# A change to a kernel

A Trainium2 kernel in raw Bass. Each change is traced through the code before it is run; then its result is given, and at the end why.

## The inputs

From the reference program:

~~~python
D_MODEL = 1024
BATCH = 1
SEQ = 256
DEPTH = 4
N_MIXERS = 3
RET_HEADS = 4
RET_DK = D_MODEL // RET_HEADS
RET_DV = 2 * RET_DK
RET_CHUNK = 128
GN_EPS = 1e-5
LRU_WIDTH = (5 * D_MODEL) // 4
LRU_BLOCKS = 10
LRU_BLOCK_DIM = LRU_WIDTH // LRU_BLOCKS
CONV_WIDTH = 4
LRU_C = 8.0
MLA_HEADS = 8
MLA_NOPE = 128
MLA_ROPE = 64
MLA_V = 128
MLA_Q_RANK = 384
MLA_KV_RANK = 256
ATTN_BLOCK = 128
D_FF = 4 * D_MODEL
ROPE_BASE = 10000.0
LN_EPS = 1e-5
RMS_EPS = 1e-6
ALPHA = (2.0 * DEPTH) ** 0.25
BETA = (8.0 * DEPTH) ** -0.25
N_RET = (DEPTH + 2) // 3
N_LRU = (DEPTH + 1) // 3
N_MLA = DEPTH // 3
DEPTH_2 = 1
GRID_W = 64
DILATED_GROUPS = ((128, 1), (512, 4), (2048, 16))
N_GROUPS_A = len(DILATED_GROUPS)
HEADS_PER_GROUP_A = 8
HEAD_DIM_A = 64
N_HEADS_A = N_GROUPS_A * HEADS_PER_GROUP_A
GROUP_WIDTH_A = HEADS_PER_GROUP_A * HEAD_DIM_A
A_QKV_WIDTH = 3 * N_HEADS_A * HEAD_DIM_A
BAND_BLK = 64
N_HEADS_B = 8
N_KV_B = 2
GQA_GROUP_B = N_HEADS_B // N_KV_B
HEAD_DIM_B = 128
def setup_inputs(seed=0):
    out = dict(first_inputs(seed))
    for name, value in second_inputs(seed + 1).items():
        if name != "x":
            out[name + "_2"] = value
    return out
def setup_inputs(seed=0):
    import zlib
    import numpy as np
    out = dict(_drawn_inputs(seed))
    spreads = {}
    factors = {'ret_gn_g': 8.0,
     'lru_conv_b': 8.0,
     'lru_b_a': 8.0,
     'lru_b_x': 8.0,
     'mla_q_norm': 8.0,
     'mla_kv_norm': 8.0,
     'mla_w_uq': 3.061,
     'mix_norm_2': 6.994,
     'b_gate_2': 8.0,
     'q_norm_2': 8.0,
     'k_norm_2': 8.0,
     'ffn2_norm_2': 2.87}
    for name, (base, spread) in spreads.items():
        noise = np.random.default_rng([zlib.crc32(name.encode()), seed]).standard_normal(out[name].shape)
        drawn = base * np.exp(spread * noise) if base else spread * noise
        out[name] = __import__('jax').numpy.asarray(drawn.astype(out[name].dtype))
    for name, factor in factors.items():
        out[name] = (out[name] * factor).astype(out[name].dtype)
    return out
~~~

## The kernel

This version passes the check below. Parts that the changes do not touch are left out, as marked.

~~~python
from contextlib import ExitStack
import numpy as np
import concourse.bass as bass
from concourse import mybir
from concourse.alu_op_type import AluOpType as ALU
F32 = mybir.dt.float32
F32R = mybir.dt.float32r
I32 = mybir.dt.int32
ACT = mybir.ActivationFunctionType
AX_X = mybir.AxisListType.X
P = 128
D = 1024
S = 256
TT = S // P
KD = D // P
RET_ORDER = ("v0", "q0", "q1", "k0", "k1", "g0", "v1", "v2", "g1", "o0", "v3", "g2", "o1", "g3", "o2", "o3")
DEPTH = 4
# ... lines 18 to 22 left out
MLA_H, MLA_Q, MLA_KV, MLA_ROPE = 8, 384, 256, 64
# ... lines 24 to 28 left out
A_G, A_H, A_HD = 3, 8, 64
# ... lines 30 to 35 left out
C_ID = 0
C_RT = C_ID + P
C_AX = C_RT + P
C_INV = C_AX + 2 * TT * 64
C_KEEP = C_INV + 2
# ... lines 41 to 57 left out
    for layer in range(DEPTH):
# ... lines 59 to 74 left out
def program(nc, x, positions, slabs, consts, vecs1, vecs2, gains, qk_gain, rel_bias, out):
    WIDTH, FIRST = slab_widths()
# ... lines 77 to 79 left out
    with ctx:
        def sb(name, shape, dt=F32, where=ctx):
            return where.enter_context(nc.sbuf_tensor(name, shape, dt))
# ... lines 83 to 90 left out
        cst = sb("cst", [P, C_KEEP])
# ... lines 92 to 97 left out
        mv = sb("mv", [P, TT, 2])
# ... lines 99 to 111 left out
        ar = ExitStack()
# ... lines 113 to 123 left out
        ar = ExitStack()
# ... lines 125 to 142 left out
        ar = ExitStack()
# ... lines 144 to 148 left out
        ar = ExitStack()
# ... lines 150 to 157 left out
        ar.close()
        ar = ExitStack()
        m_qn = sb("m_qn", [P, MLA_H, S], F32, ar)
        m_qr = sb("m_qr", [P, MLA_H // 2, S], F32, ar)
        m_kn = sb("m_kn", [P, MLA_H, S], F32, ar)
        m_kr = sb("m_kr", [P, 2, S], F32, ar)
        m_v = sb("m_v", [P, TT, MLA_H * P], F32, ar)
        er = ExitStack()
        m_c = sb("m_c", [P, TT, 704], F32, er)
        m_kp = sb("m_kp", [P, TT, P], F32, er)
        m_junk = sb("m_junk", [P, MLA_Q], F32, er)
        m_ss = sb("m_ss", [P, TT, 2], F32, er)
        m_rs = sb("m_rs", [P, TT, 2], F32, er)
        m_cv = sb("m_cv", [P, 5, S], F32, er)
        m_chi = sb("m_chi", [P, 5, S], F32R, er)
        m_clo = sb("m_clo", [P, 5, S], F32R, er)
        m_x = sb("m_x", [P, 2, S], F32, er)
        m_xc = sb("m_xc", [P, 2, S], F32, er)
        m_xs = sb("m_xs", [P, 2, S], F32, er)
        er.close()
        m_p = [sb(f"m_p{i}", [P, 384], F32, ar) for i in range(2)]
        m_pt = [sb(f"m_pt{i}", [P, 384], F32, ar) for i in range(2)]
        m_nm = sb("m_nm", [P, 2, 2], F32, ar)
        m_sum = sb("m_sum", [P, 2, 2], F32, ar)
        m_rec = sb("m_rec", [P, 2, 2], F32, ar)
        mo_hi = sb("mo_hi", [P, MLA_H, S], F32R, ar)
        mo_lo = sb("mo_lo", [P, MLA_H, S], F32R, ar)
        ar.close()
        one.close()
        two = ExitStack()
        ar = ExitStack()
        g_first = sb("g_first", [P, D], F32, ar)
        ar.close()
        oa_hi = sb("oa_hi", [P, 4, S], F32R, two)
        oa_lo = sb("oa_lo", [P, 4, S], F32R, two)
        ar = ExitStack()
        a_qk = [sb("a_qk0", [P, 4 * A_G, S], F32, ar)]
        ar.close()
        ar = ExitStack()
# ... lines 197 to 199 left out
        ar = ExitStack()
# ... lines 201 to 205 left out
        ar = ExitStack()
# ... lines 207 to 215 left out
        ar = ExitStack()
# ... lines 217 to 219 left out
        er = ExitStack()
# ... lines 221 to 249 left out
        slab_used = sem("slab_used")
        bank_full = [sem(f"bank_full{i}") for i in range(4)]
# ... lines 252 to 305 left out
        qr_done = sem("qr_done")
# ... lines 307 to 325 left out
        mrg_lo_ready = sem("mrg_lo_ready")
        out_stored = sem("out_stored")
# ... lines 328 to 333 stand in the diff
        def take(*key, slot=None, times=1):
            if slot is None:
                slot = turn_of[0] % 4
                turn_of[0] += 1
            ticket[key] = (slot, uses[slot])
            uses[slot] += times
# ... lines 340 to 348 left out
        for layer in range(DEPTH):
# ... lines 350 to 389 left out
            else:
                for s in range(2):
                    for t in range(TT):
                        take("c", s, t)
# ... lines 394 to 414 stand in the diff
            take_transposes(2 * layer + 1)
# ... lines 416 to 419 left out
            take("ffn", 0, slot, slot=slot, times=FFN_B)
# ... lines 421 to 431 stand in the diff
                    take("as", hd + 1, g)
            if hd in BESIDE_A:
                take(*BESIDE_A[hd][0])
            for g in range(A_G):
# ... lines 436 to 444 left out
        for hd in range(B_H):
# ... lines 446 to 459 left out
        def psum(*key):
            return bank[ticket[key][0]]
        def full(*key):
            slot, n = ticket[key]
            return bank_full[slot], n + 1
        def read(*key):
            slot, n = ticket[key]
            return bank_read[slot], n + 1
        def read_sem(*key):
            return bank_read[ticket[key][0]]
        released = {}
# ... lines 471 to 481 left out
        for layer in range(DEPTH):
            g0 = FIRST["mix", layer]
            if layer % 3 == 0:
                for i in range(4):
                    released[ret_slab(layer, "qk"[i // 2] + str(i % 2))] = full("qk", layer, 2 * i + 1)
                    released[ret_slab(layer, f"g{i}")] = full("g", layer, 2 * i + 1)
                    released[ret_slab(layer, f"v{i}")] = full("v", layer, i, 1)
                by_down([ret_slab(layer, f"o{i}") for i in range(4)], 2 * layer)
            elif layer % 3 == 1:
                for i in range(5):
                    released[g0 + i + (i > 2)] = full("lin", 2 * i + 1)
                released[g0 + 3] = full("ri", LRU_N - 1)
                by_down([g0 + 6 + i for i in range(3)], 2 * layer)
# ... lines 495 to 501 stand in the diff
            for b in range(MLP_B):
                s1, n1 = full("mlp", layer, 1)
                released[g0 if b == 0 else g0 + 2 * b - 1] = (s1, n1 + b)
                released[g0 + 2 + 2 * b if b < MLP_B - 1 else g0 + 2 * MLP_B - 1] = \
                    (down_done, (MLP_B - 1) * layer + b + 1) if b < MLP_B - 1 \
                    else (acc_full, 2 * acc_number(2 * layer + 1) + 2)
        for f in range(2):
            g0 = FIRST["ffn", f]
# ... lines 510 to 515 left out
        g0 = FIRST["hybrid"]
# ... lines 517 to 528 left out
        N_LN = 2 * DEPTH
# ... lines 530 to 532 left out
        def normed_count(n, t):
            if n in (N_LN - 1, N_LN):
                return 2 * (N_LN - 1) + 2 * t + (n - N_LN + 1) + 1
            return 2 * n + t + 1
        AFTER_NORM = {}
        for layer in range(DEPTH):
            AFTER_NORM[2 * layer] = FIRST["mlp", layer]
            AFTER_NORM[2 * layer + 1] = FIRST["mix", layer + 1] if layer + 1 < DEPTH else FIRST["ffn", 0]
        AFTER_NORM.update({N_LN: None, N_LN + 1: FIRST["hybrid"], N_LN + 2: FIRST["ffn", 1], N_LN + 3: N_SLABS})
        HALVED = {}
        for f in range(2):
# ... lines 544 to 551 stand in the diff
        def gains_count(n):
            return 32 * (n + 1) if n < N_LN - 1 else 32 * N_LN + 16 if n == N_LN - 1 else 32 * N_LN + 16 * (n - N_LN + 1)
        block = ctx.enter_context(nc.Block())
        @block.sync
        def _(sp):
# ... lines 557 to 561 left out
            sp.dma_start(cst[:, :], consts[:, 0:C_KEEP]).then_inc(ident_loaded, 16)
# ... lines 563 to 591 left out
        def _(pool):
# ... lines 593 to 598 left out
            for n in range(N_NORMS):
# ... lines 600 to 617 left out
                if n == N_LN + 2:
                    pool.wait_ge(bias_stored, 16)
                    for hd in range(A_H):
                        if hd == 0:
                            pool.wait_ge(ht_hi_ready, 4 * (N_LN + 2))
                        if hd >= 2:
                            pool.wait_ge(*read("as", hd - 2, A_G - 1))
# ... lines 625 to 627 left out
                for g in BEFORE_NORM.get(n, []) + [AFTER_NORM[n]]:
# ... lines 629 to 638 left out
                    nc.gpsimd.tensor_tensor(w_lo[slot][:, half:], raw[slot][:, half:],
                                            w_hi[slot][:, half:].bitcast(F32), ALU.subtract).then_inc(lo_ready, 1)
        @block.tensor
        def _(pe):
            down_count = [0]
            def wait_free(*key):
                slot, n = ticket[key]
                if n > 0:
                    pe.wait_ge(bank_read[slot], n)
            def need(g):
                pe.wait_ge(lo_ready, g + 1)
# ... lines 650 to 653 left out
            def up_pair(key, g, offsets, kn, kstep, xhi, xlo, i0=0):
                s = g % 2
                wait_free(*key)
                for j, off in enumerate(offsets):
                    for k in range(kn):
                        if xhi is ht_hi:
                            need_ht(k)
                        a = k * kstep + off
                        m = up(psum(*key)[:, j * S:(j + 1) * S], w_hi[s][:, a:a + P], w_lo[s][:, a:a + P],
                               xhi[:, i0 + k, :], xlo[:, i0 + k, :], k == 0, k == kn - 1)
                m.then_inc(bank_full[ticket[key][0]], 1)
            def tokens(key, g, t, width, kn, kstep, off, xhi, xlo, i0=0):
                s = g % 2
                wait_free(*key)
                o = psum(*key)[:, 0:width]
                c = slice(t * P, (t + 1) * P)
                for k in range(kn):
                    if xhi is ht_hi:
                        need_ht(k, [t])
                    a = k * kstep + off
                    nc.tensor.matmul(o, xhi[:, i0 + k, c], w_hi[s][:, a:a + width], start=k == 0, stop=False)
                    nc.tensor.matmul(o, xhi[:, i0 + k, c], w_lo[s][:, a:a + width], start=False, stop=False)
                    m = nc.tensor.matmul(o, xlo[:, i0 + k, c], w_hi[s][:, a:a + width], start=False,
                                         stop=k == kn - 1)
                m.then_inc(bank_full[ticket[key][0]], 1)
# ... lines 679 to 697 left out
            def down_end(n, first, done, a, b, a_ahead=0, b_ahead=None):
                ga, kna, ahi, alo, ia, a_ready = a
                gb, knb, bhi, blo, ib, b_ready = b
                if b_ahead is None:
                    b_ahead = knb // 2
                a_ready()
                if first:
                    acc_free(n, 0)
                part(0, ga, ahi, alo, ia, range(kna), first)
                if first:
                    acc_free(n, 1)
                if a_ahead:
                    m = part(1, ga, ahi, alo, ia, range(a_ahead), first)
                    if a_ahead == kna:
                        m.then_inc(done, 1)
                b_ready()
                part(0, gb, bhi, blo, ib, range(knb), last=True, halves=(0,)).then_inc(acc_half, 1)
                part(0, gb, bhi, blo, ib, range(knb), last=True, halves=(1,)).then_inc(acc_full, 1)
                if a_ahead < kna:
                    part(1, ga, ahi, alo, ia, range(a_ahead, kna), first and a_ahead == 0).then_inc(done, 1)
                part(1, gb, bhi, blo, ib, range(knb), last=True, halves=(0,)).then_inc(acc_half, 1)
                n = N_LN if n == N_LN - 1 else n
                if n not in TR_AFTER:
                    part(1, gb, bhi, blo, ib, range(knb), last=True, halves=(1,)).then_inc(acc_full, 1)
                    return
                if b_ahead < knb:
                    part(1, gb, bhi, blo, ib, range(b_ahead), halves=(1,))
                    transposes(n, 0)
                    part(1, gb, bhi, blo, ib, range(b_ahead, knb), last=True, halves=(1,)).then_inc(acc_full, 1)
                else:
                    part(1, gb, bhi, blo, ib, range(knb), last=True, halves=(1,)).then_inc(acc_full, 1)
                    transposes(n, 0)
                transposes(n, 1)
            def transposes(n, t):
                source = h if n is None or n < N_LN else hn
                tr = 0 if n is None else TR_AFTER[n]
                for half in range(2):
# ... lines 735 to 742 left out
                    m.then_inc(bank_full[ticket[key][0]], 1)
# ... lines 744 to 750 left out
            def retention(layer):
# ... lines 752 to 764 left out
                def score(hd):
# ... lines 766 to 772 left out
                    m.then_inc(bank_full[ticket[key][0]], 1)
                def scores_values(hd):
                    pe.wait_ge(*read("sc", layer, hd))
                    for t in range(TT):
# ... lines 777 to 783 left out
                        m.then_inc(bank_full[ticket[key][0]], 1)
                def rows_transposed(hd):
                    for t in range(TT):
# ... lines 787 to 792 left out
                        m.then_inc(bank_full[ticket[key][0]], 1)
# ... lines 794 to 826 left out
            def lru(layer):
# ... lines 828 to 837 left out
                for n in range(LRU_N):
# ... lines 839 to 845 left out
                    m.then_inc(bank_full[ticket[key][0]], 1)
# ... lines 847 to 855 left out
            def mla(layer):
# ... lines 857 to 864 left out
                for i in range(3):
# ... lines 866 to 872 left out
                    m.then_inc(bank_full[ticket[key][0]], 1)
                key = ("rot", 0)
                wait_free(*key)
                pe.wait_ge(*read("ct", 2))
# ... lines 877 to 904 stand in the diff
                        m = nc.tensor.matmul(dst, m_qr[:, hd // 2, q0:q0 + P], m_kr[:, hd % 2, 0:keys],
                                             start=False, stop=True)
# ... lines 907 to 920 stand in the diff
                    for i in range(3):
                        m = nc.tensor.transpose(psum(*key)[:, i * P:(i + 1) * P],
                                                m_p[hd % 2][:, i * P:(i + 1) * P], ident)
# ... lines 924 to 929 stand in the diff
                    ob = psum("mo", hd // 2)
                    nc.tensor.matmul(ob[:, o:o + S], m_v[:, 0, hd * P:(hd + 1) * P], pt[:, 0:S],
                                     start=True, stop=False)
                    m = nc.tensor.matmul(ob[:, o + P:o + S], m_v[:, 1, hd * P:(hd + 1) * P], pt[:, S:S + P],
                                         start=False, stop=True)
                    if hd % 2 == 1:
                        m.then_inc(bank_full[ticket["mo", hd // 2][0]], 1)
                def heads_ready(i):
                    need(g0 + 5 + i)
                    for p in range(2):
                        pe.wait_ge(*read("mo", 2 * i + p))
                down_end(2 * layer, True, slab_used, *((g0 + 5 + i, 4, mo_hi, mo_lo, 4 * i, lambda i=i: heads_ready(i))
                                                       for i in range(2)))
            def mlp(layer):
                g0 = FIRST["mlp", layer]
                n0 = ticket["mlp", layer, 0][1]
                n1 = ticket["mlp", layer, 1][1]
                par = g0 % 2
                def hidden(b, count, slot):
                    pe.wait_ge(lo_ready, count)
                    for i, n in ((0, n0), (1, n1)):
# ... lines 951 to 958 left out
                        m.then_inc(bank_full[i], 1)
# ... lines 960 to 976 left out
            def ffn(f):
# ... lines 978 to 981 left out
                def hidden(b, count, slot):
                    pe.wait_ge(lo_half, b + (FFN_B * f + 1))
                    for i, n in ((0, n0), (1, n1)):
# ... lines 985 to 994 left out
                        m.then_inc(bank_full[i], 1)
# ... lines 996 to 1013 left out
            def hybrid():
# ... lines 1015 to 1020 left out
                def values_a(i, t):
                    need(g0 + AV_SLAB[i])
                    tokens(("av", i, t), g0 + AV_SLAB[i], t, 512, KD, 512, 0, ht_hi, ht_lo)
                def rows_b(s, t):
                    need(g0 + 9 + s)
                    tokens(("b", s, t), g0 + 9 + s, t, 512, KD, 512, 0, ht_hi, ht_lo)
                def gates(i):
                    need(g0 + 12 + i // 2)
                    c = i % 2 * 256
                    up_pair(("gt", i), g0 + 12 + i // 2, (c, c + P), KD, 512, ht_hi, ht_lo)
                def beside(hd, i):
                    if hd in BESIDE_A:
                        kind, *which = BESIDE_A[hd][i]
# ... lines 1034 to 1042 stand in the diff
                    r = slice(64 * (hd % 2), 64 * (hd % 2) + 64)
                    if hd == 4:
                        for u in range(6):
                            pe.wait_ge(*read("aq", 1, u))
                    for g in range(A_G):
# ... lines 1048 to 1050 left out
                        for t in range(TT):
                            m = nc.tensor.matmul(psum(*key)[:, t * S:(t + 1) * S],
                                                 a_qk[hd // 4][r, c, t * P:(t + 1) * P],
# ... lines 1054 to 1059 stand in the diff
                for hd in range(A_H):
                    if hd + 1 < A_H:
                        score(hd + 1)
                    beside(hd, 0)
                    pe.wait_ge(a_prob, hd + 1)
                    for g in range(A_G):
# ... lines 1066 to 1072 left out
                        m.then_inc(bank_full[ticket[key][0]], 1)
# ... lines 1074 to 1086 left out
                    m.then_inc(bank_full[ticket[key][0]], 1)
                for i in range(4):
                    gates(i)
                for i in range(5):
# ... lines 1091 to 1098 left out
                    m.then_inc(bank_full[ticket[key][0]], 1)
                for i in range(5):
                    pe.wait_ge(*read("bt", i))
                def score_b(hd):
# ... lines 1103 to 1107 left out
                    m.then_inc(bank_full[ticket[key][0]], 1)
                score_b(0)
                for hd in range(B_H):
# ... lines 1111 to 1122 left out
                    m.then_inc(bank_full[ticket[key][0]], 1)
# ... lines 1124 to 1131 left out
                    if hd % 2 == 1:
                        m.then_inc(bank_full[ticket["bo", hd // 2][0]], 1)
# ... lines 1134 to 1154 left out
            for i, (src, n) in enumerate(((vrow1, V_ONE), (vrow2, V_TWO))):
                wait_free("vec", i)
                nc.tensor.transpose(psum("vec", i)[:, 0:n], src[:, :], cst[0:n, C_ID:C_ID + n])\
                    .then_inc(bank_full[ticket["vec", i][0]], 1)
            pe.wait_ge(set_up, 3)
            for g in range(A_G):
                wait_free("bias", g)
                nc.tensor.matmul(psum("bias", g)[0:A_H, :], tab[:, g * A_H:(g + 1) * A_H],
                                 hot[0:N_BUCKETS + 1, g, :], start=True, stop=True)\
                    .then_inc(bank_full[ticket["bias", g][0]], 1)
# ... lines 1165 to 1171 left out
        def _(act):
# ... lines 1173 to 1178 left out
            def split(g, i=0, width=None):
# ... lines 1180 to 1184 left out
                if g in HALVED or g in POOLED:
# ... lines 1186 to 1188 left out
                    nc.scalar.activation(w_hi[slot][:, half:], raw[slot][:, half:], ACT.Copy).then_inc(hi_ready, 1)
                else:
                    nc.scalar.activation(w_hi[slot][:, 0:w], raw[slot][:, 0:w], ACT.Copy).then_inc(hi_ready, 1)
            def split_one():
                g = split_next[0]
                if g < N_SLABS:
                    split(g)
                split_next[0] += 1
            def copy_bank(key, dst, width=512):
                act.wait_ge(*full(*key))
                nc.scalar.activation(dst, psum(*key)[:, 0:width], ACT.Copy).then_inc(read_sem(*key), 1)
            def pair(ap):
                return ap[:, :].rearrange("p (a s) -> p a s", a=2)
# ... lines 1202 to 1235 left out
            def retention(layer):
# ... lines 1237 to 1252 left out
                def gated_hi(hd):
                    for t in range(TT):
                        act.wait_ge(*read("yt", layer, hd, t))
                        if hd >= 2 and t == 0:
                            act.wait_ge(*released[ret_slab(layer, f"o{hd - 2}")])
# ... lines 1258 to 1282 left out
            def lru(layer):
                g0 = FIRST["mix", layer]
                def conv_hi(n):
# ... lines 1286 to 1288 left out
                    nc.scalar.activation(lu_hi[:, n % 6, :], lru_u[:, n, :], ACT.Copy).then_inc(u_hi, 1)
# ... lines 1290 to 1338 left out
                def gated_hi(i):
                    a, b = LRU_GROUPS[i]
                    act.wait_ge(y_done, i + 1)
                    if i == 1:
                        act.wait_ge(*released[g0 + 6])
                    c = 4 if i == 2 else 0
                    nc.scalar.activation(lu_hi[:, c:c + b - a, :], lru_u[:, a:b, :], ACT.Copy).then_inc(y_hi, 1)
# ... lines 1346 to 1359 left out
            def mla(layer):
# ... lines 1361 to 1376 left out
                    nc.scalar.activation(m_ss[:, t, 1:2], m_ss[:, t, 1:2], ACT.Sqrt, bias=eps[:, 1:2],
                                         scale=1.0 / MLA_KV).then_inc(c_std, 1)
# ... lines 1379 to 1390 stand in the diff
                    act.wait_ge(m_max, hd + 1)
                    for i, (a, b) in enumerate(((0, P), (P, 384))):
                        ins = nc.scalar.activation(m_p[hd % 2][:, a:b], m_p[hd % 2][:, a:b], ACT.Exp,
                                                   bias=m_nm[:, hd % 2, i:i + 1],
                                                   accum_out=m_sum[:, hd % 2, i:i + 1])
# ... lines 1396 to 1407 stand in the diff
                        key = ("mo", hd // 2)
                        act.wait_ge(*full(*key))
                        nc.scalar.activation(mo_hi[:, hd - 1:hd + 1, :], pair(psum(*key)), ACT.Copy)\
                            .then_inc(mo_hi_ready, 1)
            def mlp(layer):
                g0 = FIRST["mlp", layer]
                def square(b, slot=0):
# ... lines 1415 to 1426 left out
            def ffn(f):
# ... lines 1428 to 1430 left out
                def silu(b):
                    act.wait_ge(bank_full[0], b + (n0 + 1))
                    nc.scalar.activation(ffn_s[:, :, :], pair(bank[0]), ACT.Silu).then_inc(bank_read[0], 1)
                def value_hi(b, slot=0):
                    act.wait_ge(bank_read[1], b + (n1 + 1))
                    nc.scalar.activation(ffn_hi[slot][:, :, :], ffn_v[:, :, :], ACT.Copy).then_inc(ffn_hi_done, 1)
# ... lines 1437 to 1449 left out
            def hybrid():
# ... lines 1451 to 1459 left out
                def values_a(i, t):
                    key = ("av", i, t)
                    if i == 1:
                        copy_bank(key, a_v[:, t, 2, :])
                    else:
                        act.wait_ge(*full(*key))
                        c = 256 * (i // 2)
                        nc.scalar.activation(a_v[:, t, 0:2, c:c + 256], pair(psum(*key)), ACT.Copy)\
                            .then_inc(read_sem(*key), 1)
# ... lines 1469 to 1478 left out
                def beside(hd, i):
                    if hd in BESIDE_A:
                        kind, *which = BESIDE_A[hd][i]
                        {"aq": rows_a, "av": values_a, "b": rows_b}[kind](*which)
                for u in range(6):
# ... lines 1484 to 1493 stand in the diff
                        rows = a_p[hd % 2][:, t, :, :]
# ... lines 1495 to 1501 stand in the diff
                    beside(hd, 0)
                    for g in range(A_G):
                        copy_bank(("at", hd, g), a_pt[:, g, :])
                    if hd > 0:
                        split_one()
                    beside(hd, 1)
# ... lines 1508 to 1607 left out
        def _(dve):
# ... lines 1609 to 1614 left out
            def split(g, i=0):
# ... lines 1616 to 1618 left out
                if g in HALVED:
                    half = SLAB // 2
                    dve.wait_ge(hi_half, i + HALVED[g])
                    nc.vector.tensor_tensor(w_lo[slot][:, 0:half], raw[slot][:, 0:half],
                                            w_hi[slot][:, 0:half].bitcast(F32), ALU.subtract).then_inc(lo_half, 1)
                    dve.wait_ge(hi_ready, i * 2 + (g + 1))
                    nc.vector.tensor_tensor(w_lo[slot][:, half:], raw[slot][:, half:],
                                            w_hi[slot][:, half:].bitcast(F32), ALU.subtract).then_inc(lo_ready, 1)
                else:
                    dve.wait_ge(hi_ready, i * 2 + (g + 1))
                    nc.vector.tensor_tensor(w_lo[slot][:, 0:w], raw[slot][:, 0:w], w_hi[slot][:, 0:w].bitcast(F32),
                                            ALU.subtract).then_inc(lo_ready, 1)
            def split_one():
                g = split_next[0]
                if g < N_SLABS and g not in BY_POOL:
                    split(g)
                split_next[0] += 1
            def pair(ap):
                return ap[:, :].rearrange("p (a s) -> p a s", a=2)
# ... lines 1638 to 1649 left out
            def norm_tile(n, t, before=None):
# ... lines 1651 to 1670 left out
                if n < N_LN:
                    link(ins)
                    nc.vector.bn_aggr(mv[:, t, :], st6[:, :, :].rearrange("p a b -> p (a b)")).then_inc(var_ready, 1)
# ... lines 1674 to 1700 left out
            def retention(layer):
# ... lines 1702 to 1739 left out
                def group_norm(hd):
                    for t in range(TT):
# ... lines 1742 to 1749 left out
                        nc.vector.tensor_scalar(ret_y[:, t, :], psum(*key)[:, :], gmv[:, 0:1], grs[:, 0:1],
                                                ALU.subtract, ALU.mult).then_inc(read_sem(*key), 1)
# ... lines 1752 to 1781 left out
            def lru(layer):
# ... lines 1783 to 1797 left out
                def conv_lo(n):
                    dve.wait_ge(u_hi, n + 1)
                    nc.vector.tensor_tensor(lu_lo[:, n % 6, :], lru_u[:, n, :], lu_hi[:, n % 6, :].bitcast(F32),
                                            ALU.subtract).then_inc(u_lo, 1)
# ... lines 1802 to 1844 left out
                def gated_lo(i):
# ... lines 1846 to 1849 left out
                    nc.vector.tensor_tensor(lu_lo[:, c, :], lru_u[:, a:b, :], lu_hi[:, c, :].bitcast(F32),
                                            ALU.subtract).then_inc(y_lo, 1)
# ... lines 1852 to 1863 left out
            def mla(layer):
# ... lines 1865 to 1886 left out
                nc.vector.tensor_tensor(m_xc[:, 0, :], m_x[:, 0, :], mla_cos[:, :], ALU.mult).then_inc(kx_done, 1)
# ... lines 1888 to 1894 left out
                nc.vector.tensor_tensor(m_xs[:, 0, :], psum(*key)[:, 0:S], mla_sin[:, :], ALU.mult)\
# ... lines 1896 to 1898 left out
                for i in range(2):
                    r = slice(64 * i, 64 * i + 64)
                    ins = nc.vector.tensor_tensor(m_kr[r, i, :], m_xc[r, 0, :], m_xs[r, 0, :], ALU.add)
# ... lines 1902 to 1909 stand in the diff
                    dve.wait_ge(*full(*key))
                    nc.vector.tensor_tensor(m_xs[:, :, :], pair(psum(*key)), twice(mla_sin), ALU.mult)\
# ... lines 1912 to 1918 stand in the diff
                    dve.wait_ge(*full(*key))
# ... lines 1920 to 1934 left out
                masked(0)
                for hd in range(MLA_H):
# ... lines 1937 to 1942 stand in the diff
                        nc.vector.tensor_tensor(mo_lo[:, hd - 1:hd + 1, :], pair(psum(*key)),
                                                mo_hi[:, hd - 1:hd + 1, :].bitcast(F32), ALU.subtract)\
                            .then_inc(read_sem(*key), 1)
            def mlp(layer):
                g0 = FIRST["mlp", layer]
                n0 = ticket["mlp", layer, 0][1]
                n1 = ticket["mlp", layer, 1][1]
                base = MLP_B * layer
                def relu(b):
                    for i, n in ((0, n0), (1, n1)):
                        dve.wait_ge(bank_full[i], b + (n + 1))
                        nc.vector.tensor_scalar(mlp_r[:, 2 * i:2 * i + 2, :], pair(bank[i]), 0.0, None, ALU.max)\
# ... lines 1955 to 1959 left out
                def low(b, slot=0):
                    dve.wait_ge(mid_hi, b + (base + 1))
                    dve.wait_ge(relu_done, b + (base + 1))
                    nc.vector.tensor_tensor(mlp_lo[slot][:, :, :], mlp_sq[:, :, :], mlp_hi[slot][:, :, :].bitcast(F32),
                                            ALU.subtract).then_inc(mid_lo, 1)
# ... lines 1965 to 1978 left out
            def ffn(f):
# ... lines 1980 to 1983 left out
                def value(b):
                    dve.wait_ge(bank_full[1], b + (n1 + 1))
# ... lines 1986 to 1988 left out
                def low(b, slot=0):
                    dve.wait_ge(ffn_hi_done, b + (base + 1))
                    nc.vector.tensor_tensor(ffn_lo[slot][:, :, :], ffn_v[:, :, :], ffn_hi[slot][:, :, :].bitcast(F32),
                                            ALU.subtract).then_inc(ffn_lo_done, 1)
# ... lines 1993 to 2002 left out
                dve.wait_ge(ffn_lo_done, base + FFN_B - 1)
                value(FFN_B - 1)
# ... lines 2005 to 2011 stand in the diff
                    if hd >= 2:
                        dve.wait_ge(*full("at", hd - 2, A_G - 1))
                    dve.wait_ge(bias_loaded[hd % 2], 16 * (hd // 2 + 1))
                    for g in range(A_G):
# ... lines 2016 to 2025 left out
                def normed(hd):
# ... lines 2027 to 2029 left out
                    for t in range(TT):
                        ins = nc.vector.tensor_scalar(p[:, t, :, :], p[:, t, :, :], a_rec[:, hd % 2, t:t + 1], None,
# ... lines 2032 to 2037 stand in the diff
                    normed(hd)
                    if hd > 0:
# ... lines 2040 to 2043 left out
                    nc.vector.tensor_tensor(oa_lo[r, hd // 2, ::-1], psum(*key)[r, 0:S],
                                            oa_hi[r, hd // 2, ::-1].bitcast(F32), ALU.subtract)\
# ... lines 2046 to 2203 left out
    for hd in range(RET_H):
# ... lines 2205 to 2233 left out
    for layer in range(DEPTH):
# ... lines 2235 to 2289 left out
~~~

## The check

Each version is built for the chip and then run in the instruction-level simulator with its race detector on. The run must end, and the outputs must be finite and agree with the reference within bounds. A version can fail by a data race, a semaphore race, a deadlock, NaN or inf, wrong values, a read of memory that it has not written, or a refusal by the build. The simulator fills memory that was never written with NaN and refuses most reads of bytes that still belong to an earlier tile.

## Change 1, to the kernel above

~~~diff
--- before.py
+++ after.py
@@ -328,6 +328,7 @@
         BESIDE_A = {hd: [("aq", 1, 2 * hd), ("aq", 1, 2 * hd + 1)] for hd in range(3)}
         BESIDE_A[3] = [("av", 2, t) for t in range(TT)]
         BESIDE_A.update({4 + s: [("b", s, t) for t in range(TT)] for s in range(3)})
+        BESIDE_M = {0: [("qn", 2)], 1: [("qr", 1)], 2: [("rot", 2), ("qn", 3)], 3: [("mv", 0, 1), ("mv", 1, 1)]}
         uses = [0] * 4
         ticket = {}
         turn_of = [0]
@@ -394,21 +395,20 @@
                 for i in range(3):
                     take("ct", i)
                 take("rot", 0)
-                for s in range(2):
-                    take("qn", 2 * s)
-                    take("qn", 2 * s + 1)
-                    take("qr", s)
-                for s in range(2):
-                    take("rot", 1 + s)
+                take("qn", 0)
+                take("qn", 1)
+                take("qr", 0)
+                take("rot", 1)
                 for i in range(4):
                     take("kn", i)
                 take("ms", 0)
                 for t in range(TT):
-                    for i in range(2):
-                        take("mv", t, i)
+                    take("mv", t, 0)
                 for hd in range(MLA_H):
                     if hd + 1 < MLA_H:
                         take("ms", hd + 1)
+                    for key in BESIDE_M.get(hd, []):
+                        take(*key)
                     take("mt", hd)
                     if hd % 2 == 0:
                         take("mo", hd // 2)
@@ -421,11 +421,11 @@
         take_transposes(2 * DEPTH + 1)
         for u in range(6):
             take("aq", 0, u)
+        for g in range(A_G):
+            take("as", 0, g)
         for i in range(2):
             for t in range(TT):
                 take("av", i, t)
-        for g in range(A_G):
-            take("as", 0, g)
         for hd in range(A_H):
             if hd + 1 < A_H:
                 for g in range(A_G):
@@ -495,7 +495,8 @@
             else:
                 for i in range(2):
                     released[g0 + i] = full("c", i, 1)
-                    released[g0 + 2 + i] = full("qr", i)
+                released[g0 + 2] = full("qr", 0)
+                released[g0 + 3] = full("qn", 3)
                 released[g0 + 4] = full("mv", 1, 1)
                 by_down([g0 + 5, g0 + 6], 2 * layer)
             g0 = FIRST["mlp", layer]
@@ -544,8 +545,8 @@
             for b in range(FFN_B):
                 HALVED[FIRST["ffn", f] + (0 if b == 0 else 2 * b - 1)] = FFN_B * f + b + 1
         BEFORE_NORM = {2 * layer: [FIRST["mix", layer] + i for i in slabs_in_stage]
-                       for layer, slabs_in_stage in ((1, (4,)), (2, (5, 6)))}
-        BEFORE_NORM[N_LN + 2] = [FIRST["hybrid"] + i for i in (16, 17)]
+                       for layer, slabs_in_stage in ((1, (4, 6)), (2, (5, 6)))}
+        BEFORE_NORM[N_LN + 2] = [FIRST["hybrid"] + i for i in (14, 15, 16, 17)]
         BY_POOL = sorted(g for v in BEFORE_NORM.values() for g in v) + [g for g in AFTER_NORM.values()
                                                                         if g is not None and g < N_SLABS]
         POOLED = {g: i + 1 for i, g in enumerate(g for g in sorted(BY_POOL) if g not in HALVED)}
@@ -877,28 +878,46 @@
                 nc.tensor.matmul(psum(*key)[:, 0:S], cst[:, C_RT:C_RT + P], m_x[:, 0, :], start=True, stop=True)\
                     .then_inc(bank_full[ticket[key][0]], 1)
                 pe.wait_ge(c_lo, 1)
-                for s in range(2):
-                    need(g0 + 2 + s)
-                    for i in range(2):
-                        up_pair(("qn", 2 * s + i), g0 + 2 + s, (i * 256, i * 256 + P), 3, 768, m_chi, m_clo)
-                    up_pair(("qr", s), g0 + 2 + s, (512, 512 + P), 3, 768, m_chi, m_clo)
-                for s in range(2):
-                    key = ("rot", 1 + s)
-                    wait_free(*key)
-                    pe.wait_ge(*read("qr", s))
-                    nc.tensor.matmul(psum(*key)[:, :], cst[:, C_RT:C_RT + P],
-                                     m_qr[:, 2 * s:2 * s + 2, :].rearrange("p a s -> p (a s)"),
-                                     start=True, stop=True).then_inc(bank_full[ticket[key][0]], 1)
+                def beside(kind, *which):
+                    if kind == "qn":
+                        i, = which
+                        need(g0 + 2 + i // 2)
+                        c = i % 2 * 256
+                        up_pair(("qn", i), g0 + 2 + i // 2, (c, c + P), 3, 768, m_chi, m_clo)
+                    elif kind == "qr":
+                        s, = which
+                        need(g0 + 2 + s)
+                        up_pair(("qr", s), g0 + 2 + s, (512, 512 + P), 3, 768, m_chi, m_clo)
+                    elif kind == "rot":
+                        i, = which
+                        key = ("rot", i)
+                        wait_free(*key)
+                        pe.wait_ge(*read("qr", i - 1))
+                        nc.tensor.matmul(psum(*key)[:, :], cst[:, C_RT:C_RT + P],
+                                         m_qr[:, 2 * i - 2:2 * i, :].rearrange("p a s -> p (a s)"),
+                                         start=True, stop=True).then_inc(bank_full[ticket[key][0]], 1)
+                    else:
+                        t, i = which
+                        tokens(("mv", t, i), g0 + 4, t, 512, 2, 2048, 1024 + 512 * i, m_chi, m_clo, 3)
+                beside("qn", 0)
+                beside("qn", 1)
+                beside("qr", 0)
+                beside("rot", 1)
                 need(g0 + 4)
                 for i in range(4):
                     up_pair(("kn", i), g0 + 4, (i * 256, i * 256 + P), 2, 2048, m_chi, m_clo, 3)
-                pe.wait_ge(qr_done, 3)
+                pe.wait_ge(qr_done, 2)
                 for i in range(4):
+                    pe.wait_ge(*read("kn", i))
+                for i in range(2):
                     pe.wait_ge(*read("qn", i))
-                    pe.wait_ge(*read("kn", i))
                 def score(hd):
                     key = ("ms", hd)
                     wait_free(*key)
+                    if hd == 4:
+                        pe.wait_ge(qr_done, 3)
+                    if hd >= 4:
+                        pe.wait_ge(*read("qn", hd // 2))
                     for o, q0, keys in ((0, 0, P), (P, P, S)):
                         dst = psum(*key)[:, o:o + keys]
                         nc.tensor.matmul(dst, m_qn[:, hd, q0:q0 + P], m_kn[:, hd, 0:keys], start=True, stop=False)
@@ -907,14 +926,12 @@
                     m.then_inc(bank_full[ticket[key][0]], 1)
                 score(0)
                 for t in range(TT):
-                    for i in range(2):
-                        tokens(("mv", t, i), g0 + 4, t, 512, 2, 2048, 1024 + 512 * i, m_chi, m_clo, 3)
-                for t in range(TT):
-                    for i in range(2):
-                        pe.wait_ge(*read("mv", t, i))
+                    beside("mv", t, 0)
                 for hd in range(MLA_H):
                     if hd + 1 < MLA_H:
                         score(hd + 1)
+                    for key in BESIDE_M.get(hd, []):
+                        beside(*key)
                     key = ("mt", hd)
                     wait_free(*key)
                     pe.wait_ge(m_prob, hd + 1)
@@ -924,6 +941,9 @@
                     m.then_inc(bank_full[ticket[key][0]], 1)
                     if hd % 2 == 0:
                         wait_free("mo", hd // 2)
+                    if hd % 4 == 0:
+                        for t in range(TT):
+                            pe.wait_ge(*read("mv", t, hd // 4))
                     pe.wait_ge(*read("mt", hd))
                     o = (hd % 2) * S
                     pt = m_pt[hd % 2]
@@ -1034,9 +1054,6 @@
                         {"aq": rows_a, "av": values_a, "b": rows_b}[kind](*which)
                 for u in range(6):
                     rows_a(0, u)
-                for i in range(2):
-                    for t in range(TT):
-                        values_a(i, t)
                 for u in range(6):
                     pe.wait_ge(*read("aq", 0, u))
                 def score(hd):
@@ -1054,6 +1071,9 @@
                                                  a_qk[hd // 4][r, 2 * A_G + c, :], start=True, stop=True)
                         m.then_inc(bank_full[ticket[key][0]], 1)
                 score(0)
+                for i in range(2):
+                    for t in range(TT):
+                        values_a(i, t)
                 for i in range(2):
                     for t in range(TT):
                         pe.wait_ge(*read("av", i, t))
@@ -1379,12 +1399,20 @@
                 act.wait_ge(*read("ct", 2))
                 nc.scalar.activation(m_chi[:, :, :], m_cv[:, :, :], ACT.Copy).then_inc(c_hi, 1)
                 split_one()
-                for s in range(2):
-                    for i in range(2):
-                        copy_bank(("qn", 2 * s + i), m_qn[:, 4 * s + 2 * i:4 * s + 2 * i + 2, :]
-                                  .rearrange("p a s -> p (a s)"))
-                    copy_bank(("qr", s), m_qr[:, 2 * s:2 * s + 2, :].rearrange("p a s -> p (a s)"))
-                    split_one()
+                def beside(kind, *which):
+                    if kind == "qn":
+                        i, = which
+                        copy_bank(("qn", i), m_qn[:, 2 * i:2 * i + 2, :].rearrange("p a s -> p (a s)"))
+                    elif kind == "qr":
+                        s, = which
+                        copy_bank(("qr", s), m_qr[:, 2 * s:2 * s + 2, :].rearrange("p a s -> p (a s)"))
+                    elif kind == "mv":
+                        t, i = which
+                        copy_bank(("mv", t, i), m_v[:, t, 512 * i:512 * i + 512])
+                beside("qn", 0)
+                beside("qn", 1)
+                beside("qr", 0)
+                split_one()
                 for i in range(4):
                     copy_bank(("kn", i), m_kn[:, 2 * i:2 * i + 2, :].rearrange("p a s -> p (a s)"))
                 def exps(hd):
@@ -1396,12 +1424,13 @@
                     ins.then_inc(m_exp, 1)
                 exps(0)
                 for t in range(TT):
-                    for i in range(2):
-                        copy_bank(("mv", t, i), m_v[:, t, 512 * i:512 * i + 512])
+                    beside("mv", t, 0)
                 for hd in range(MLA_H):
+                    for key in BESIDE_M.get(hd, []):
+                        beside(*key)
                     if hd + 1 < MLA_H:
                         exps(hd + 1)
-                    if hd == 2:
+                    if hd in (4, 6):
                         split_one()
                     copy_bank(("mt", hd), m_pt[hd % 2][:, :], 384)
                     if hd % 2 == 1:
@@ -1484,10 +1513,6 @@
                     rows_a(0, u)
                     if u % 2 == 1:
                         split_one()
-                for i in range(2):
-                    for t in range(TT):
-                        values_a(i, t)
-                    split_one()
                 def exps(hd):
                     act.wait_ge(a_max, hd + 1)
                     for t in range(TT):
@@ -1495,7 +1520,12 @@
                         ins = nc.scalar.activation(rows, rows, ACT.Exp, bias=a_nm[:, hd % 2, t:t + 1],
                                                    accum_out=a_sum[:, hd % 2, t:t + 1])
                     ins.then_inc(a_exp, 1)
-                exps(0)
+                for i in range(2):
+                    for t in range(TT):
+                        values_a(i, t)
+                    split_one()
+                    if i == 0:
+                        exps(0)
                 for hd in range(A_H):
                     if hd + 1 < A_H:
                         exps(hd + 1)
@@ -1902,8 +1932,7 @@
                 ins.then_inc(qr_done, 1)
                 split_one()
                 split_one()
-                split_one()
-                for s in range(2):
+                def rotated(s):
                     key = ("rot", 1 + s)
                     q = m_qr[:, 2 * s:2 * s + 2, :]
                     dve.wait_ge(qr_done, 1 + s)
@@ -1912,7 +1941,7 @@
                         .then_inc(read_sem(*key), 1)
                     link(nc.vector.tensor_tensor(m_xc[:, :, :], q, twice(mla_cos), ALU.mult))
                     nc.vector.tensor_tensor(q, m_xc[:, :, :], m_xs[:, :, :], ALU.add).then_inc(qr_done, 1)
-                split_one()
+                rotated(0)
                 def masked(hd):
                     key = ("ms", hd)
                     p = m_p[hd % 2]
@@ -1937,6 +1966,10 @@
                     if hd + 1 < MLA_H:
                         masked(hd + 1)
                     normed(hd)
+                    if hd == 2:
+                        rotated(1)
+                    if hd == 5 or hd == 6:
+                        split_one()
                     if hd % 2 == 1:
                         key = ("mo", hd // 2)
                         dve.wait_ge(mo_hi_ready, hd // 2 + 1)
@@ -2005,7 +2038,7 @@
                 split_one()
                 low(FFN_B - 1, 1)
             def hybrid():
-                for s in range(5):
+                for s in range(3):
                     split_one()
                 def biased(hd):
                     p = a_p[hd % 2]
@@ -2032,6 +2065,8 @@
                                                       ALU.mult)
                     ins.then_inc(a_prob, 1)
                 biased(0)
+                split_one()
+                split_one()
                 for hd in range(A_H):
                     if hd + 1 < A_H:
                         biased(hd + 1)
~~~

### Trace

1. The diff, hunk by hunk.
- `BESIDE_M`: a new table of MLA work placed beside heads 0 to 3.
- MLA takes: qn 2, qn 3, qr 1, rot 2 and mv(t, 1) move into the head loop, which changes the rotation over four PSUM banks.
- Hybrid takes: `as` of head 0 now precedes `av`.
- `released`: g0+3 is now freed by qn 3.
- `BEFORE_NORM`: slab 6 of layer 1 and hybrid slabs 14 and 15 go to Pool.
- PE `mla`: `beside`, later waits on `qr_done`, qn and mv, and mv inside the loop.
- PE `hybrid`: `values_a` after `score(0)`.
- ACT `mla` and `hybrid`: copies into m_qn, m_qr, m_v and a_v are moved, and so are the splits.
- DVE `mla` and `hybrid`: `rotated(1)` (m_xc, m_xs, m_qr) goes to head 2, and the splits are moved.

2. Bank turns in MLA. `slot = turn_of[0] % 4; turn_of[0] += 1` gives slots strictly in take order. With qn 0 counted as 0, the list is:
- qn0 0, qn1 1, qr0 2, rot1 3, kn 4 to 7, ms0 8, mv(0,0) 9, mv(1,0) 10.
- Head 0: ms1 11, qn2 12, mt0 13, mo0 14.
- Head 1: ms2 15, qr1 16, mt1 17.
- Head 2: ms3 18, rot2 19, qn3 20, mt2 21, mo1 22.
- Head 3: ms4 23, mv(0,1) 24, mv(1,1) 25, mt3 26.

Two uses share a bank when their numbers are equal modulo 4; an unknown starting offset does not alter this. PE's issue order matches: score, beside, mt, mo.

3. First trips. Does any `wait_free` need a read that comes only later?
- Head 0: qn2 (12) follows ms0 (8), read by DVE in `masked(0)`. mt0 (13) follows mv(0,0) (9), which ACT copies before its loop. mo0 (14) follows mv(1,0) (10), likewise copied.
- Head 1: ms2 (15) follows ms1 (11), read by `masked(1)`. qr1 (16) follows qn2 (12), copied by ACT at head 0 before `exps(1)`. mt1 (17) follows mt0 (13).

The span of mo0 runs from 14 to its last matmul at head 1, after mt1 at 17. No take in 15 to 17 shares its bank, so these trips go through.

4. Head 2.
- ms3 (18) follows mo0 (14). mo0 was completed at head 1 by `if hd % 2 == 1: m.then_inc(...)`. ACT makes mo_hi, then DVE writes mo_lo and does `.then_inc(read_sem(*key), 1)`. This proceeds.
- rot2 (19) follows ms2 (15), read by `masked(2)`. It also waits for `read("qr", 1)`, which ACT gives at head 1.
- qn3 (20) follows qr1 (16), and mt2 (21) follows mt1 (17).
- mo1 (22) follows ms3 (18), read by `masked(3)`.

On DVE, `normed(2)` precedes `rotated(1)`, so `m_prob` reaches 3 without rot2. The rot2 matmul precedes mt2 on PE, so `rotated(1)` can finish. Nothing waits backwards here.

5. Head 3, a trip with two extra takes.
- ms4 (23) follows rot2 (19), read by `rotated(1)`. `qr_done` reaches 3 there, and qn2 was copied at head 0.
- mv(0,1) (24) follows qn3 (20), copied by ACT at head 2.
- mv(1,1) (25) follows mt2 (21), copied by ACT.
- mt3 (26) follows number 22, which is mo1. Is mo1 already read?

mo1 holds heads 2 and 3: `ob = psum("mo", hd // 2)` with `o = (hd % 2) * S`. Its `bank_full` increment comes only at `hd % 2 == 1`, after the head 3 value matmuls. Those stand on PE after `key = ("mt", hd)` / `wait_free(*key)` of the same trip.

6. The counts confirm this. `ticket[key] = (slot, uses[slot])` gives mt3 an n equal to all earlier uses of that bank, mo1 included. `pe.wait_ge(bank_read[slot], n)` therefore needs the increment for mo1.

That increment is DVE's subtraction into mo_lo[2:4], after `mo_hi_ready` 2. ACT raises that only after `act.wait_ge(*full("mo", 1))`. PE gives that full count only after mt3, its copy and the value matmuls.

The chain closes on itself: PE at mt3 waits for DVE, DVE for ACT, ACT for PE. Each wait is in its own program order, so no timing escapes it. ACT separately stands at `copy_bank(("mt", 3), ...)`, which also needs PE.

Could the old order have had it? There mo was followed by ms and mt, a distance of 2. The new distance is 4, a full turn of the banks.

7. The overlay of the `er` buffers, since m_chi and m_clo are now read inside the head loop while tensors opened after `er.close()` are written. In bytes from the start of m_c, without padding:
- m_c 5632, m_kp to 6656, m_junk to 8192, m_ss and m_rs to 8224, m_cv to 13344.
- m_chi 13344 to 18464, m_clo to 23584, then m_x, m_xc, m_xs.
- The later set: m_p and m_pt to 6144, three small tensors to 6192, mo_hi to 14384, mo_lo 14384 to 22576.

If the freed space is reused from its start, mo_lo heads 0 and 1 (14384 to 16432) cover nearly all of m_chi chunks 1 and 2. qn3 at head 2 reads chunks 0 to 2.

Is that a race? PE's `score(3)` first waits for the read of mo0 (step 4), whose increment sits on the DVE instruction that wrote mo_lo. The write is ordered before the read, so qn3 would compute q of heads 6 and 7 from overwritten data. That would be a wrong value, not a race. m_xc and m_xs lie above 22576, so `rotated(1)` is safe from it.

8. The remaining places, briefly.
- Hybrid: PE does `score(0)` and then the four `values_a`. ACT does av for i = 0, `exps(0)`, then av for i = 1. `exps(0)` needs `a_max` 1 from `biased(0)`, whose bank reads need only `score(0)` and the bias.
- With `as` of head 0 at turns 6 to 8 after aq, the av turns 9 to 12 reuse banks whose readers do not depend on av.
- The Pool waits before norm N_LN + 2 and the split order rest partly on omitted lines, so they stay unjudged.

9. Weighing. The cycle of steps 5 and 6 uses only printed lines and occurs on every schedule, at head 3 of the single MLA layer. The overwritten m_chi of step 7 depends on the allocator, and would show as wrong values only in a run that ends. This run cannot end. The forecast is a deadlock, with PE waiting at mt3 for the bank that mo1 still holds.

Verdict before the run: it deadlocks (chance of passing: 3 in 100).

### Result

The version read memory that it had not written, or went out of bounds.

~~~text
RuntimeError: Attempt to read data for sbuf tensor m_chi (id: 83) accessed memory that's potentially conflicting with
  - mo_lo (line 82, 
~~~

## Trying a fix

Step 7 found it: the refused tensor is `m_chi`, its bytes are now owned by `mo_lo`, and `qn` 3 at head 2 is the likely reader; the message is cut inside the `mo_lo` entry. The patch also ends the bank cycle of steps 5 and 6, not yet reached.

~~~diff
--- before.py
+++ after.py
@@ -169,10 +169,10 @@
         m_ss = sb("m_ss", [P, TT, 2], F32, er)
         m_rs = sb("m_rs", [P, TT, 2], F32, er)
+        m_x = sb("m_x", [P, 2, S], F32, er)
+        m_xc = sb("m_xc", [P, 2, S], F32, er)
+        m_xs = sb("m_xs", [P, 2, S], F32, er)
         m_cv = sb("m_cv", [P, 5, S], F32, er)
         m_chi = sb("m_chi", [P, 5, S], F32R, er)
         m_clo = sb("m_clo", [P, 5, S], F32R, er)
-        m_x = sb("m_x", [P, 2, S], F32, er)
-        m_xc = sb("m_xc", [P, 2, S], F32, er)
-        m_xs = sb("m_xs", [P, 2, S], F32, er)
         er.close()
         m_p = [sb(f"m_p{i}", [P, 384], F32, ar) for i in range(2)]
@@ -329,5 +329,5 @@
         BESIDE_A[3] = [("av", 2, t) for t in range(TT)]
         BESIDE_A.update({4 + s: [("b", s, t) for t in range(TT)] for s in range(3)})
-        BESIDE_M = {0: [("qn", 2)], 1: [("qr", 1)], 2: [("rot", 2), ("qn", 3)], 3: [("mv", 0, 1), ("mv", 1, 1)]}
+        BESIDE_M = {0: [("qn", 2)], 1: [("qr", 1)], 2: [("rot", 2), ("qn", 3)], 3: [("mv", 0, 1)], 4: [("mv", 1, 1)]}
         uses = [0] * 4
         ticket = {}
~~~

`m_xs` now ends at 14368, below `mo_lo` at 14384; `m_chi` starts at 19488, above heads 0 to 3 of `mo_lo`, which end at 18480. Heads 4 and 5 are stored only after the last `mv`. The total stays 29728. `mt` 3 becomes turn 25, against `mo` 1 at 22, so the cycle opens. The risk lies in a check by whole tensor, an allocator that places differently, or a later hybrid fault. Chance of passing: 77 in 100.

The patched version passed the check.

The run confirms the two hunks together; neither was tested alone, and the patched version was not run on a chip. It cures the fault: at each read of `m_chi`, `m_clo`, `m_xc` or `m_xs`, no byte read belongs to a later tensor. `mo_hi` shares bytes with `m_xc` and `m_xs`, and `mo_lo` with `m_chi`, but those bytes are stored only after the last read of the scratch tensor. Given up is one placement: `mv`(1,1) goes beside head 4. No other printed place needs mending.

## Why change 1 failed

The deciding rule is the check's: most reads of bytes that still belong to another tile are refused, this read of `m_chi` among them. Before the change qn, qr, kn and mv were all issued before the head loop, and PE waited for their reads there, so `m_chi` and `m_clo` were no longer read when the first head pair was stored.

The bank cycle has its own rule, which no run showed alone: a use whose turn is four after an open one waits for a read that must not depend on it. Before the change only ms and mt stood between a `mo` and its completion.

A chip would be harmed too: by the code's waits, q of heads 6 and 7 comes from overwritten chunks, and PE then stands at head 3.

The trace in hindsight. Step 9 went wrong. It said the overwritten `m_chi` "would show as wrong values only in a run that ends", and step 7 likewise spoke of "a wrong value". That fits a chip, but the check refuses most reads of bytes belonging to another tile, this one among them, so the run stops at the read. Step 7 placed that read at head 2 and step 5 the blocked mt at head 3; putting the two in order would have given the refused read instead of the deadlock. Leaving the overlay as allocator-dependent also weighed it too low.

Steps 5 and 6 hold on a recount, but the failing run stopped before their deadlock. The patched version does not have it: mo1 is still turn 22, mt3 is turn 25 and follows mt2 (21), and the next user of mo1's bank is ms5 (26) at head 4.

To carry over. When reads of a scratch tensor move later in a kernel with overlaid SBUF scopes, compare, byte range by byte range, the last read with the first write to the same bytes by any tensor opened after its scope closed. Two tensors may overlap, and one may be written in part before the other's last read, as `mo_lo` and `m_chi` are in the patched version, as long as no byte is read after the other tensor has taken it and the write that takes it is ordered after the earlier accesses to it. An overlaid read that the check refuses, met early in the run, stops the simulator before a later deadlock.
